# A change to a kernel

A Trainium2 kernel in raw Bass. Each change is traced through the code before it is run; then its result is given, and at the end why.

## The inputs

From the reference program:

~~~python
D_MODEL = 1024
BATCH = 1
SEQ = 256
DEPTH = 1
DEC_BATCH = 8
DEC_SEQ = 1
PAST_LEN = 2048
PAGE_SIZE = 128
MLA_HEADS = 8
Q_LORA = 256
KV_LORA = 128
QK_NOPE = 128
QK_ROPE = 64
V_HEAD = 128
ROPE_THETA = 10000.0
ATTN_SCALE = (QK_NOPE + QK_ROPE) ** -0.5
Q_BLOCK = 128
GLA_HEADS = 4
GLA_DK = 128
GLA_DV = 256
GLA_RANK = 16
GLA_TAU = 16.0
GLA_CHUNK = 64
N_MEM = 256
MEM_HEADS = 4
MEM_HEAD_DIM = 128
N_EXPERTS = 32
TOP_K = 4
D_FF = 1024
SWIGLU_LIMIT = 7.0
SWIGLU_ALPHA = 1.702
EPS = 1e-6
MLA_V_WIDTH = MLA_HEADS * V_HEAD
GLA_K_WIDTH = GLA_HEADS * GLA_DK
GLA_V_WIDTH = GLA_HEADS * GLA_DV
MEM_WIDTH = MEM_HEADS * MEM_HEAD_DIM
IN_SPLITS = (Q_LORA, KV_LORA, QK_ROPE, GLA_K_WIDTH, GLA_K_WIDTH, GLA_V_WIDTH, GLA_V_WIDTH, GLA_RANK, D_MODEL, D_MODEL)
D_IN = Q_LORA + KV_LORA + QK_ROPE + 2 * GLA_K_WIDTH + 2 * GLA_V_WIDTH + GLA_RANK + 2 * D_MODEL
kernel_name = "hybrid_mla_gla_moe_decode_step"
~~~

The reference program's inputs, by name, type and shape:

~~~text
x_prompt: float32 [1, 256, 1024]
x_sample: float32 [8, 1, 1024]
cache_kv_latent: float32 [1, 160, 128, 128]
cache_k_rope: float32 [1, 160, 128, 64]
state_gla: float32 [1, 8, 4, 128, 256]
cache_mem_k: float32 [1, 8, 256, 4, 128]
cache_mem_v: float32 [1, 8, 256, 4, 128]
page_table: int32 [8, 16]
mem_prompt: float32 [1, 256, 1024]
g_attn: float32 [1, 1024]
w_in: float32 [1, 1024, 5584]
g_q: float32 [1, 256]
g_kv: float32 [1, 128]
w_uq: float32 [1, 256, 1536]
w_uk: float32 [1, 128, 8, 128]
w_uv: float32 [1, 128, 8, 128]
w_a2: float32 [1, 16, 512]
b_a: float32 [1, 512]
g_gla: float32 [1, 256]
w_o_mla: float32 [1, 1024, 1024]
w_o_gla: float32 [1, 1024, 1024]
w_out: float32 [1, 1024, 1024]
g_mem: float32 [1, 1024]
w_mk: float32 [1, 1024, 512]
w_mv: float32 [1, 1024, 512]
g_cross: float32 [1, 1024]
w_mq: float32 [1, 1024, 512]
w_mo: float32 [1, 512, 1024]
g_ffn: float32 [1, 1024]
w_router: float32 [1, 1024, 32]
b_router: float32 [1, 32]
w_gate_up: float32 [1, 32, 1024, 2048]
b_gate_up: float32 [1, 32, 2048]
w_down: float32 [1, 32, 1024, 1024]
b_down: float32 [1, 32, 1024]
g_final: float32 [1024]
~~~

## The kernel

This version passes the check below. Parts that the changes do not touch are left out, as marked.

~~~python
from contextlib import ExitStack
import numpy as np
import concourse.bass as bass
from concourse import mybir
ALU = mybir.AluOpType
ACT = mybir.ActivationFunctionType
F32 = mybir.dt.float32
I32 = mybir.dt.int32
U32 = mybir.dt.uint32
AX = mybir.AxisListType.X
P = 128
D = 1024
KC = D // P
PROMPT, SAMPLE = 256, 8
T = PROMPT + SAMPLE
TILES = [(0, 128), (128, 128), (256, 8)]
H_MLA, NOPE, ROPE, LORA = 8, 128, 64, 128
H_GLA, DK, DV, CH = 4, 128, 256, 64
NCH = PROMPT // CH
H_MEM, NMEM = 4, 256
# ... lines 21 to 24 left out
EPS = 1e-6
# ... lines 26 to 31 left out
C_CQ, C_CKV, C_KR, C_GQ, C_GK, C_GV, C_GG, C_GA, C_ZM, C_ZG = 0, 256, 384, 448, 960, 1472, 2496, 3520, 3536, 4560
GAINS = {"g_attn": 0, "g_mem": 8, "g_cross": 16, "g_ffn": 24, "g_final": 32, "g_q": 40, "g_kv": 42, "g_gla": 43, "b_a": 45}
N_GAINS = 49
# ... lines 35 to 41 left out
A_NORMED, A_TABLE = 19840, 19840 + KC * T
# ... lines 43 to 85 left out
LIN = (["cq0", "cq1", "ckv", "kr", "rotk"] + [f"mk{h}" for h in range(4)] + ["mv0", "mv1"]
# ... lines 87 to 90 left out
       + [f"kv{n}" for n in range(8)] + ["gg6", "gg7", "spick"]
       + [f"go{n}" for n in range(4)]
       + [f"zm{c}" for c in range(8)] + [f"zg{c}" for c in range(8)]
       + [f"om{c}" for c in range(8)] + [f"og{c}" for c in range(8)] + [f"wo{c}" for c in range(8)]
# ... lines 95 to 103 stand in the diff
        + [n for u in range(16) for n in TURN_AT_UNIT.get(u, []) + [f"pt{u}"]]
        + ["ko0", "ko1"] + [f"gt{h}" for h in range(4)]
        + [f"xk{b}_{g}" for b in range(8) for g in range(2)] + ["xp0", "xp1", "xst", "xp2", "xp3"]
        + [f"hn{2 * tt + g}" for g in range(2) for tt in range(3)] + ["cwt"])
TI = {n: i for i, n in enumerate(TURN)}
RING = [("in_a", "kr"), ("mk", "mk3"), ("mv", "mv1"), ("uq", "qr7"), ("gv0", "gv3"), ("gq", "gq3"), ("gk", "gk3"), ("gv1", "gv7"),
        ("uv", "uv7"), ("gg0", "gg3"), ("gg1", "gg7"), ("zm0", "zm3"), ("zm1", "zm7"), ("zg0", "zg3"), ("zg1", "zg7"),
        ("om0", "om3"), ("om1", "om7"), ("og0", "og3"), ("og1", "og7"), ("wo0", "wo3"), ("wo1", "wo7"), ("mq", "mq3"), ("mo", "mo7")]
# ... lines 112 to 119 left out
def build(nc, ins, outs, consts, gains):
# ... lines 121 to 125 left out
    with ctx:
        sems = {}
        def S(name):
            if name not in sems:
                sems[name] = ctx.enter_context(nc.semaphore("s_" + name))
            return sems[name]
        def sb(name, n, dt=F32, p=P):
            return ctx.enter_context(nc.sbuf_tensor(name, [p, n], dt))
        B = [ctx.enter_context(nc.psum_tensor(f"bank{i}", [P, 512], F32)) for i in range(8)]
# ... lines 135 to 139 left out
        gT = sb("gains_t", N_GAINS)
        rstd2 = sb("rstd_two", T)[:].rearrange("p (o t) -> p o t", t=T)
        A = sb("arena", ARENA)
        normed = A[:, A_NORMED:A_NORMED + KC * T]
# ... lines 144 to 148 left out
        ident, ones = con("ident"), con("ones")
# ... lines 150 to 154 left out
        def view(o, n, b=None):
            v = A[:, o:o + n]
            return v if b is None else v.rearrange("p (a b) -> p a b", b=b)
# ... lines 158 to 161 left out
        h_T = resid[:].rearrange("p (c t) -> p c t", t=T)
        n_T = normed.rearrange("p (c t) -> p c t", t=T)
# ... lines 164 to 172 left out
        cq, ckvT, krT, rotk = small(2 * T, T), small(T), small(T), small(T)
        rstd = small(T, T)
# ... lines 175 to 192 left out
        def lin_bank(name):
            return B[LI[name] % 4]
# ... lines 195 to 198 left out
        def turn_bank(name):
            return KEY_BANKS[turn_bank_number(TI[name])]
        def turn_sem(name):
            return S("turned_by_dve" if TI[name] % 2 == 0 else "turned_by_act")
        def turned(eng, name):
            eng.wait_ge(turn_sem(name), TI[name] // 2 + 1)
        def lin_done(eng, name):
            eng.wait_ge(S("product_out"), LI[name] + 1)
        def lin_full(eng, name):
            eng.wait_ge(S("product_full"), LI[name] + 1)
# ... lines 209 to 215 stand in the diff
        x_tok = xview(0, 3072, D)
        m_tok = xview(3072, 2048, D)
# ... lines 218 to 223 stand in the diff
        o_past = xview(7728, 256, 128)
        att = [xview(6144 + 256 * i, 256) for i in range(2)]
        attT = [xview(6656 + 256 * i, 256, 128) for i in range(2)]
        nmx = xview(7168, 48)
        UNITS = [(h, qb, (qb + 1) * 128) for h in range(H_MLA) for qb in range(2)]
        gqT, gkT = view(15408, 1056, T), view(15408 + 1056, 1056, T)
        gla, gb = view(2048, 1056, T), view(2048 + 1056, 1056, T)
# ... lines 231 to 247 left out
        Kx = view(11520, 8192).rearrange("p (b t n) -> p b t n", b=8, t=2)
        KxT = [view(10496 + 1024 * b, 1024, NMEM) for b in range(8)]
        Vx = [xview(1024 * b, 1024, 512) for b in range(8)]
# ... lines 251 to 289 left out
        def hn_parts(i):
            tt, g = i // 2, i % 2
            n = TILES[tt][1]
            src = turn_bank(f"hn{i}")[0:n, :].rearrange("t (p k) -> t k p", k=KC)
            parts = [(0, 0, KC)] if tt < 2 else [(0, 0, 4), (32, 4, KC)]
# ... lines 295 to 298 left out
        def _(sp):
            def into(n, nk, cols):
                return slot(n)[:, 0:nk * cols].rearrange("p (c n) -> p c n", c=nk)
            trunk = {"in_a": (w_cols(w_in, 0, 448), 8, 448), "mk": (w_cols(w_mk, 0, 512), 8, 512), "mv": (w_cols(w_mv, 0, 512), 8, 512),
                     "uq": (w_cols(w_uq, 0, 1536), 2, 1536),
                     "uv": (w_uv[0].rearrange("r h v -> r (h v)")[:, None, :], 1, 1024),
                     "gq": (w_cols(w_in, C_GQ, 512), 8, 512), "gk": (w_cols(w_in, C_GK, 512), 8, 512),
                     "mq": (w_cols(w_mq, 0, 512), 8, 512), "mo": (w_cols(w_mo, 0, 1024), 4, 1024)}
            for half in range(2):
                for name, w, at in (("gv", w_in, C_GV), ("gg", w_in, C_GG), ("zm", w_in, C_ZM), ("zg", w_in, C_ZG),
# ... lines 309 to 318 stand in the diff
                elif before_in_slot(n):
                    lin_full(sp, RING[before_in_slot(n)[-1]][1])
# ... lines 321 to 329 stand in the diff
                sp.dma_start(slot(n).rearrange("p (c n) -> p c n", n=rows.shape[-1]), rows).then_inc(S(f"slot{n}_loaded"), 16)
            def gate_up_of(e, j):
                if isinstance(e, int):
                    return w_gate_up[0, e].rearrange("(p c) n -> p c n", p=P)[:, 2 * j:2 * j + 2, :]
# ... lines 334 to 366 left out
            lin_full(sp, last_reader[2])
            load_expert(2, gate_up_of(0, 2))
            lin_full(sp, "xs")
            load_expert(6, gate_up_of(0, 3))
            lin_full(sp, "xpv1")
            load_expert(4, gate_up_of(1, 0))
# ... lines 373 to 379 stand in the diff
            sp.wait_ge(S("turn_full"), TI["hn5"] + 1)
            for h in range(2):
                load_expert(DOWN_SLOT[h], down_of(0, h))
            loads_of_pass(0)
            sp.wait_ge(S("npass"), 1)
            npass = sp.value_load(whole[0:1, 0:1], min_val=1, max_val=MAX_PASS)
            with sp.If(npass > 1):
# ... lines 387 to 391 left out
            sp.wait_ge(S(f"slot{DOWN_SLOT[0]}_used"), npass * N_DOWN)
            r = GAINS["g_final"]
            sp.dma_start(g_rows, gains[r:r + KC, :].rearrange("(o c) p -> o (c p)", o=1).to_broadcast([P, D])).then_inc(S("g_rows"), 16)
            for tt, (t0, n) in enumerate(TILES):
                dst = y_prompt[0, t0:t0 + n, :] if tt < 2 else y_sample[:, 0, :]
                sp.wait_ge(S("y_rows_out"), tt + 1)
                sp.dma_start(dst, y_tok[0:n, tt, :]).then_inc(S("y_stored"), 16)
            sp.wait_ge(S("y_stored"), 48)
        @block.gpsimd
# ... lines 401 to 406 stand in the diff
            pool.dma_start(b_r[:], b_router).then_inc(S("small_loaded"), 16)
            lat_rows = cache_lat[0].rearrange("n (g t) r -> (n g) (t r)", g=16)
            rope_rows = cache_rope[0].rearrange("n (g t) r -> (n g) (t r)", g=16)
# ... lines 410 to 435 left out
            for n in range(4, 16):
                pool.wait_ge(S("turn_full"), TI[f"K{n - 4}_2"] + 1)
                gather_past(n, True)
            for n in range(16):
                if n < 4:
                    pool.wait_ge(S("turn_full"), TI[f"K{n + 12}_2"] + 1)
# ... lines 442 to 455 left out
                store_state(b)
            pool.wait_ge(S("states_done"), 1)
            pool.dma_start(o_state_p[0, 0].rearrange("h k v -> k h v"), states[:, :, NCH - 1, :]).then_inc(S("state_p_out"), 16)
# ... lines 459 to 468 stand in the diff
            for j in range(4):
                pool.dma_start(b_gu[32 * j:32 * j + 32, :], b_gate_up[0, :, 512 * j:512 * j + 512]).then_inc(S("b_gate_up"), 16)
            pool.wait_ge(S("stored"), 16 * 7)
# ... lines 472 to 474 left out
        def _(pe):
            order = [0, 0]
            def open_bank(name):
                assert LIN[order[0]] == name, name
                order[0] += 1
                if LI[name] >= 4:
                    pe.wait_ge(S("product_out"), LI[name] - 3)
            def lin(name, parts, width, m=P):
                open_bank(name)
                for j, (l, r) in enumerate(parts):
                    mm = nc.tensor.matmul(lin_bank(name)[0:m, 0:width], l, r, start=(j == 0), stop=(j == len(parts) - 1))
                mm.then_inc(S("product_full"), 1)
            def turn(name, parts):
                assert TURN[order[1]] == name, name
                order[1] += 1
                i = TI[name]
                if i == KEY_TURNS[2]:
                    lin_done(pe, "own1")
                earlier = [j for j in range(i) if turn_bank_number(j) == turn_bank_number(i)]
                if earlier:
                    pe.wait_ge(turn_sem(name), earlier[-1] // 2 + 1)
                for at, src in parts:
                    k, m = src.shape[0], src.shape[-1]
                    r = src.base_partition()
                    mm = nc.tensor.transpose(turn_bank(name)[0:m, at:at + k], src, ident[r:r + k, r:r + k])
                mm.then_inc(S("turn_full"), 1)
            def norm(k, src, nchunk, width, groups=1):
                pe.wait_ge(S("squares"), squares_before(k) + 1)
                for g in range(groups):
                    for c in range(nchunk):
                        mm = nc.tensor.matmul(B[4 + g][:, 0:width], ones, src[:, (g * nchunk + c) * width:(g * nchunk + c + 1) * width],
                                              start=(c == 0), stop=(c == nchunk - 1))
                mm.then_inc(S("square_sums"), 1)
            def norm_chunk(k, c, width=T):
                pe.wait_ge(S("squares"), squares_before(k) + c + 1)
                mm = nc.tensor.matmul(B[4][:, 0:width], ones, squares[:, c * width:(c + 1) * width], start=(c == 0), stop=(c == KC - 1))
                if c == KC - 1:
# ... lines 512 to 556 stand in the diff
                lin(f"mv{t}", [(memT[:, k, t * P:(t + 1) * P], w("mv", 8, 512)[:, k, :]) for k in range(KC)], 512)
            norm(4, squares, 1, T)
            normed_done(pe, 3)
            w_ready(pe, "uq")
            for h in range(H_MLA):
                lin(f"qn{h}", [(w("uq", 2, 1536)[:, k, 192 * h:192 * h + 128], cq[:, k, :]) for k in range(2)], T)
# ... lines 563 to 580 left out
            for g in range(2):
# ... lines 582 to 587 left out
                mm.then_inc(S("product_full"), 1)
            turned(pe, "ckvt")
            for g in range(2):
# ... lines 591 to 594 left out
                mm.then_inc(S("product_full"), 1)
# ... lines 596 to 620 left out
            def turn_probs(g):
                pe.wait_ge(S("past_exp"), g + 1)
                for c in range(4):
                    turn(f"P{g}_{c}", [(128 * t, past[:, g, 512 * c + 128 * t:512 * c + 128 * t + 128]) for t in range(4)])
            for q in range(4):
                for j in range(4):
                    turn_keys(4 * q + j)
                turned(pe, f"K{4 * q + 3}_1")
                turned(pe, f"K{4 * q + 3}_2")
                for c in range(2):
# ... lines 631 to 636 stand in the diff
            early(1)
            lin_done(pe, "ga")
            for h in range(H_GLA):
                lin(f"la{h}", [(w_a2_sb[:, 128 * h:128 * h + 128], ga)], T)
# ... lines 641 to 673 left out
            def past_values(i):
# ... lines 675 to 684 left out
                mm.then_inc(S("product_full"), 1)
# ... lines 686 to 731 left out
            for tt in range(2):
                name = f"A{tt}"
                open_bank(name)
                for h in range(H_GLA):
                    for odd in range(2):
                        t0 = P * tt + CH * odd
                        mm = nc.tensor.matmul(lin_bank(name)[CH * odd:CH * odd + CH, CH * h:CH * h + CH], gkT[:, h, t0:t0 + CH],
                                              gqT[:, h, t0:t0 + CH], start=True, stop=True)
                mm.then_inc(S("product_full"), 1)
# ... lines 741 to 745 left out
            for h in range(H_GLA):
                for odd in range(2):
                    open_bank(f"kv{2 * h + odd}")
                for tt in range(2):
                    for odd in range(2):
# ... lines 751 to 753 left out
                        if tt == 1:
                            mm.then_inc(S("product_full"), 1)
# ... lines 756 to 761 left out
            mm.then_inc(S("product_full"), 1)
            pe.wait_ge(S("gla_scores"), 1)
            pe.wait_ge(S("states_done"), 1)
            for tt in range(2):
                for pair in range(2):
# ... lines 767 to 780 left out
                    mm.then_inc(S("product_full"), 1)
# ... lines 782 to 790 left out
            turned(pe, "gt2")
            turned(pe, "gt3")
            pe.wait_ge(S("gla_gated"), 2)
            for half in range(2):
                project([f"og{c}" for c in range(4 * half, 4 * half + 4)], f"og{half}", 8, 512, gla_out)
            pe.wait_ge(S("merged"), 8)
            for c in range(KC):
# ... lines 798 to 804 stand in the diff
            w_ready(pe, "mq")
            for h in range(4):
                open_bank(f"mq{h}")
                for k in range(KC):
                    if h == 0:
                        if k == KC - 1:
                            norm_chunk(5, k)
# ... lines 812 to 814 left out
                mm.then_inc(S("product_full"), 1)
# ... lines 816 to 827 left out
            def sample_scores():
# ... lines 829 to 832 left out
                for g in range(2):
                    for h in range(H_MEM):
                        for j in range(4):
                            a = 32 * (16 * g + 4 * j + h)
                            mm = nc.tensor.matmul(lin_bank("xs")[32 * j:32 * j + 32, 0:NMEM], xq_wide[:, a:a + 32], KxT[4 * g + j][:, h, :],
                                                  start=(g + h == 0), stop=(g + h == 4))
                mm.then_inc(S("product_full"), 1)
            def sample_values(g):
                open_bank(f"xpv{g}")
# ... lines 842 to 848 stand in the diff
            lin_done(pe, "mq1")
            memory_scores(0)
            memory_scores(1)
# ... lines 852 to 871 left out
            mm.then_inc(S("product_full"), 1)
# ... lines 873 to 889 left out
            for tt, (t0, n) in enumerate(TILES):
                open_bank(f"lt{tt}")
                nc.tensor.matmul(lin_bank(f"lt{tt}")[0:n, 0:NE + 1], rstd2[0:64, 0, t0:t0 + n], ident[0:64, 0:NE + 1], start=True, stop=False)
                nc.tensor.matmul(lin_bank(f"lt{tt}")[0:n, 0:NE], ones[0:1, 0:n], b_r[:], start=False, stop=True).then_inc(S("product_full"), 1)
# ... lines 894 to 899 left out
                nc.tensor.matmul(out, con("before"), take[:, tt, :], start=(tt == 0), stop=True)
            for tt in range(3):
                mm = nc.tensor.matmul(lin_bank("rk")[:, 3 * NE:4 * NE], ones, take[:, tt, :], start=(tt == 0), stop=(tt == 2))
            mm.then_inc(S("product_full"), 1)
# ... lines 904 to 938 left out
            def down_rows(n, p, e, at=None):
                pe.wait_ge(S("hT"), n + 1)
                pe.wait_ge(S("y_rows"), 2 * n + 4)
                for k in range(KC):
                    h, c = k // 4, k % 4
                    j = DOWN_SLOT[h] if at is None else at[h]
                    if c == 0:
                        pe.wait_ge(S(f"slot{j}_loaded"), 16 * (p * N_DOWN + e + 1 if at is None else (p + 1) * (NE // 2 + 1) + trunk_loads(j)))
# ... lines 947 to 1023 left out
            for c in range(KC):
                pe.wait_ge(S("added"), npass * (8 * NE // 2) + max(c - 1, 0))
                nc.tensor.matmul(B[5 + c % 2][:, 0:T], y_rows[:, 128 * c:128 * c + 128], wselT, start=True, stop=True).then_inc(S("scattered"), 1)
# ... lines 1027 to 1032 left out
        def _(act):
            order = [0]
            steps = [0]
            def link(ins):
                steps[0] += 1
                ins.then_inc(S("act_step"), 1)
                act.wait_ge(S("act_step"), steps[0])
            def out(name, dst, func=ACT.Copy, m=P, width=T, src=None, **kw):
                assert LIN[order[0]] == name, name
                order[0] += 1
                lin_full(act, name)
                nc.scalar.activation(dst, lin_bank(name)[0:m, 0:width] if src is None else src, func, **kw).then_inc(S("product_out"), 1)
            def gain(c, n, name):
                act.wait_ge(S("resid_added"), KC * n + c + 1)
                nc.scalar.activation(n_T[:, c, :], h_T[:, c, :], ACT.Copy, scale=gT[:, GAINS[name] + c:GAINS[name] + c + 1]).then_inc(S("gained"), 1)
            def turn_out(name, parts):
                assert TI[name] % 2 == 1, name
                act.wait_ge(S("turn_full"), TI[name] + 1)
                for dst, m, (a, b) in parts:
                    ins = nc.scalar.copy(dst, turn_bank(name)[0:m, a:b])
                ins.then_inc(S("turned_by_act"), 1)
# ... lines 1054 to 1074 stand in the diff
            for t in range(2):
                out(f"mv{t}", memv[:, t, :], width=512)
            root(4, rstd)
            for h in range(H_MLA):
                out(f"qn{h}", big2[:, h, :])
            for h in range(H_MLA):
                out(f"qr{h}", big3[0:64, h, :], m=ROPE)
# ... lines 1082 to 1103 left out
            def past_exp(g):
                act.wait_ge(S("past_bias"), g + 1)
                nc.scalar.activation(past_own[:, g:g + 1], past_max[:, g, 4:5], ACT.Exp, bias=past_bias[:, g:g + 1], scale=ATTN_SCALE)
                nc.scalar.activation(past[:, g, :], past[:, g, :], ACT.Exp, bias=past_bias[:, g:g + 1], scale=ATTN_SCALE,
                                     accum_out=past_sum[:, g:g + 1]).then_inc(S("past_exp"), 1)
# ... lines 1109 to 1123 left out
            def early(*numbers):
                for n in numbers:
                    if n < len(EARLY):
                        group, c = EARLY[n][:2], int(EARLY[n][2])
                        dst = {"gv": gvT, "gq": gqT, "gk": gkT}[group]
# ... lines 1129 to 1136 left out
            def decay_step(u):
# ... lines 1138 to 1147 left out
                if u == 7:
                    nc.scalar.activation(ge[:, :, PROMPT:T], gla[:, :, PROMPT:T], ACT.Exp, scale=1.0 / 16).then_inc(S("decays"), 1)
# ... lines 1150 to 1152 left out
                if u == 9:
                    nc.scalar.activation(gb[:, :, 0:PROMPT], gb[:, :, 0:PROMPT], ACT.Exp, scale=-1.0 / 16).then_inc(S("k_factors"), 1)
            def rows_of_unit(u):
                for name in TURN_AT_UNIT.get(u, []):
                    if TI[name] % 2:
                        if name == "ks":
                            dst, m = ks_tok, 8
                        else:
                            n = int(name[1])
                            c, g = n // 2, n % 2
                            dst, m = (v_tok[:, c, 512 * g:512 * g + 512], P) if n < 4 else (vs_tok[:, 512 * g:512 * g + 512], 8)
                        turn_out(name, [(dst, m, (0, 512))])
            def unit_exp(u):
                kw = UNITS[u][2]
                act.wait_ge(S("shifted"), u + 1)
                nc.scalar.activation(att[u % 2][:, 0:kw], att[u % 2][:, 0:kw], ACT.Exp, bias=nmx[:, u:u + 1],
                                     accum_out=nmx[:, 16 + u:17 + u]).then_inc(S("exped"), 1)
# ... lines 1170 to 1175 left out
            for u in range(16):
# ... lines 1177 to 1181 left out
                for name in AT_UNIT.get(u, []):
# ... lines 1183 to 1187 left out
                    else:
                        out(name, big2[:, :, PROMPT + 4 * i:PROMPT + 4 * i + 4],
                            src=lin_bank(name)[:, 0:32].rearrange("p (j h) -> p h j", j=4))
# ... lines 1191 to 1195 left out
            nc.scalar.activation(gla_junk[:, 0:DV], SCORE_BANK[:, 0:DV], ACT.Square, accum_out=gla_sum[:, 8:9]).then_inc(S("o_sample_squared"), 1)
# ... lines 1197 to 1203 left out
            nc.scalar.activation(o_smp, SCORE_BANK[:, 0:DV], ACT.Copy, scale=gla_scale[:, 8:9]).then_inc(S("o_sample"), 1)
# ... lines 1205 to 1212 left out
            out("spick", gla_out.rearrange("p (h j) t -> p j h t", j=2)[:, :, :, PROMPT:T],
                src=lin_bank("spick")[:, 0:64].rearrange("p (j h b) -> p j h b", j=2, h=H_GLA))
            for n in range(4):
                tt, pair = n // 2, n % 2
                lin_full(act, f"go{n}")
                for j in range(2):
                    i = 2 * n + j
                    nc.scalar.activation(gla_junk[:, DV * i:DV * i + DV], lin_bank(f"go{n}")[:, DV * j:DV * j + DV], ACT.Square,
                                         accum_out=gla_sum[:, i:i + 1]).then_inc(S("gla_squared"), 1)
# ... lines 1222 to 1224 left out
            for c in range(KC):
                out(f"zm{c}", sig_zm[:, c, :], ACT.Sigmoid)
                if c == 3:
                    for h in range(H_GLA):
                        if TI[f"gt{h}"] % 2:
                            act.wait_ge(S("turn_full"), TI[f"gt{h}"] + 1)
                            for j in range(2):
                                ins = nc.scalar.activation(gla_out[:, 2 * h + j, 0:PROMPT], turn_bank(f"gt{h}")[:, DV * j:DV * j + DV], ACT.Copy,
                                                           scale=gT[:, GAINS["g_gla"] + j:GAINS["g_gla"] + j + 1])
                            ins.then_inc(S("turned_by_act"), 1)
# ... lines 1235 to 1278 left out
            def rows_out(g):
                for tt in range(3):
                    i = 2 * tt + g
                    if TI[f"hn{i}"] % 2:
                        act.wait_ge(S("turn_full"), TI[f"hn{i}"] + 1)
                        for dst, src in hn_parts(i):
                            ins = nc.scalar.copy(dst, src)
                        ins.then_inc(S("turned_by_act"), 1)
# ... lines 1287 to 1302 left out
            def gathered(g):
                act.wait_ge(S("gathered"), g + 1)
                for half in range(2):
                    nc.scalar.copy(xg[:, 4 * half:4 * half + 4, :].rearrange("p a b -> p (a b)"), B[2 + 3 * half][:]).then_inc(S("x_pair"), 1)
            def hidden_out(n):
                act.wait_ge(S("hidden_turned"), n + 1)
                nc.scalar.copy(hT.rearrange("p a b -> p (a b)"), B[3][:]).then_inc(S("hT"), 1)
            def sigmoid(n):
                act.wait_ge(S("gate"), n + 1)
                nc.scalar.activation(sg, gate, ACT.Sigmoid, scale=1.702).then_inc(S("sigmoid"), 1)
# ... lines 1313 to 1320 left out
            def expert_pair(q, p, first):
# ... lines 1322 to 1332 left out
                nc.scalar.copy(wselT, B[6][:, 0:T]).then_inc(S("weights_copied"), 1)
# ... lines 1334 to 1349 left out
            for g in range(2):
                for tt, (_, n) in enumerate(TILES):
                    i = 3 * g + tt
                    act.wait_ge(S("sum_rows"), i + 1)
                    nc.scalar.activation(y_junk[0:n, i, :], Y_BANK[tt][g][0:n, :], ACT.Square, scale=float(D ** -0.5),
                                         accum_out=y_mean[0:n, 2 * tt + g:2 * tt + g + 1]).then_inc(S("sum_squared"), 1)
            for tt, (_, n) in enumerate(TILES):
                act.wait_ge(S("inverse"), 7 + tt)
                nc.scalar.activation(y_mean[0:n, 6 + tt:7 + tt], y_mean[0:n, 6 + tt:7 + tt], ACT.Sqrt).then_inc(S("rstd"), 1)
            assert order[0] == len(LIN)
        @block.vector
        def _(dve):
            V = nc.vector
            steps = [0]
            def link(ins):
                steps[0] += 1
                ins.then_inc(S("dve_step"), 1)
                dve.wait_ge(S("dve_step"), steps[0])
            def turn_out(name, parts):
                assert TI[name] % 2 == 0, name
                dve.wait_ge(S("turn_full"), TI[name] + 1)
                for dst, m, (a, b) in parts:
                    ins = V.tensor_copy(dst, turn_bank(name)[0:m, a:b])
                ins.then_inc(S("turned_by_dve"), 1)
            def square(src, dst):
                V.tensor_tensor(dst, src, src, ALU.mult).then_inc(S("squares"), 1)
# ... lines 1376 to 1382 stand in the diff
                V.reciprocal(rs[:, :, 0:width], rs[:, :, 0:width]).then_inc(S("inverse"), 1)
                dve.wait_ge(S("rstd"), k)
                for c in range(nchunk * groups):
                    r = GAINS[gain] + c % nchunk
                    V.scalar_tensor_tensor(out=dst[:, c, :], in0=src[:, c, :], scalar=gT[:, r:r + 1], in1=rs[:, c // nchunk, 0:width],
                                           op0=ALU.mult, op1=ALU.mult).then_inc(S("normed"), 1)
            def inverse_of_mean(heads):
# ... lines 1390 to 1396 stand in the diff
            def flat(v):
                return v.rearrange("p a b -> p (a b)")
            def bc(v, shape):
                return v.to_broadcast(shape)
            V.memset(krT[64:128, :], 0.0)
# ... lines 1402 to 1425 stand in the diff
            lin_done(dve, "rotk")
            V.tensor_tensor(krT[0:64, :], krT[0:64, :], con("cos", 64), ALU.mult)
            link(V.tensor_tensor(rotk[0:64, :], rotk[0:64, :], con("sin", 64), ALU.mult))
            V.tensor_tensor(krT[0:64, :], krT[0:64, :], rotk[0:64, :], ALU.add).then_inc(S("k_roped"), 1)
            square(ckvT, squares[:, 0:T])
            scale_by_rms(4, ckvT[:, None, :], ckvT[:, None, :], "g_kv", 1, T, LORA, rstd)
            turn_out("mkt0", [(squares[:, 0:512], P, (0, 512))])
# ... lines 1433 to 1436 left out
            V.tensor_tensor(big3[0:64], big3[0:64], big5[0:64], ALU.add).then_inc(S("q_roped"), 1)
# ... lines 1438 to 1454 left out
            def past_offset(g):
# ... lines 1456 to 1458 left out
                V.tensor_scalar(past_bias[:, g:g + 1], past_bias[:, g:g + 1], ATTN_SCALE, None, ALU.mult).then_inc(S("past_bias"), 1)
# ... lines 1460 to 1463 left out
            def past_total(g):
                dve.wait_ge(S("past_exp"), g + 1)
                link(V.tensor_tensor(past_sum[:, g:g + 1], past_sum[:, g:g + 1], past_own[:, g:g + 1], ALU.add))
                V.reciprocal(past_inv[:, g:g + 1], past_sum[:, g:g + 1]).then_inc(S("past_inv"), 1)
            def past_out(g):
# ... lines 1469 to 1473 left out
                V.tensor_scalar(o_past[:, g, :], o_past[:, g, :], past_inv[:, g:g + 1], None, ALU.mult).then_inc(S("o_past"), 1)
# ... lines 1475 to 1489 left out
            def unit_scores(u):
                h, qb, kw = UNITS[u]
                dve.wait_ge(S("scores"), u + 1)
                if u >= 2:
                    dve.wait_ge(S("turn_full"), TI[f"pt{u - 2}"] + 1)
# ... lines 1495 to 1499 left out
            def unit_probs(u):
# ... lines 1501 to 1504 left out
                V.tensor_scalar(s, s, nmx[:, 32 + u:33 + u], None, ALU.mult).then_inc(S("probs"), 1)
# ... lines 1506 to 1509 left out
            def recurrence_step(u):
# ... lines 1511 to 1513 left out
                if u in (4, 5):
                    for h in (2 * u - 8, 2 * u - 7):
                        V.tensor_tensor_scan(gb[:, h, 0:PROMPT], con("carry"), gla[:, h, 0:PROMPT], 0.0, ALU.mult, ALU.add).then_inc(S("cumulated"), 1)
# ... lines 1517 to 1526 left out
                if u == 10:
                    lin_done(dve, "gk3")
                    dve.wait_ge(S("k_factors"), 1)
                    V.tensor_tensor(gtmp[:, :, pr], gtmp[:, :, pr], gkT[:, :, pr], ALU.mult).then_inc(S("gla_kout"), 1)
                if u == 11:
                    V.tensor_tensor(gkT[:, :, pr], gkT[:, :, pr], gb[:, :, pr], ALU.mult).then_inc(S("gla_qk"), 1)
                if u in (12, 13):
                    turned(dve, "ks")
                    for b in range(4 * u - 48, 4 * u - 44):
                        V.tensor_scalar(k_rows[:, b, :], ks_tok, ident[64:72, 64 + b:65 + b], None, ALU.mult).then_inc(S("k_rows"), 1)
# ... lines 1537 to 1539 left out
                for name in TURN_AT_UNIT.get(u, []):
                    if TI[name] % 2 == 0:
                        if name == "ks":
                            dst, m = ks_tok, 8
                        else:
                            n = int(name[1])
                            c, g = n // 2, n % 2
                            dst, m = (v_tok[:, c, 512 * g:512 * g + 512], P) if n < 4 else (vs_tok[:, 512 * g:512 * g + 512], 8)
# ... lines 1548 to 1555 left out
            for b in range(8):
# ... lines 1557 to 1560 left out
                for h in range(4):
                    ins = V.scalar_tensor_tensor(out=st[:, h, :], in0=st[:, h, :], scalar=ge[:, h, t:t + 1],
# ... lines 1563 to 1569 left out
            V.tensor_tensor(AT3, AT3, bc(con("upto")[:, None, :], [P, 8, CH]), ALU.mult).then_inc(S("gla_scores"), 1)
# ... lines 1571 to 1574 left out
            for c in range(1, NCH):
                for h in range(4):
                    ins = V.scalar_tensor_tensor(out=states[:, h, c, :], in0=states[:, h, c - 1, :], scalar=ge[:, h, CH * c + CH - 1:CH * c + CH],
# ... lines 1578 to 1595 left out
            for h in range(H_GLA):
                if TI[f"gt{h}"] % 2 == 0:
                    dve.wait_ge(S("turn_full"), TI[f"gt{h}"] + 1)
                    for j in range(2):
                        ins = V.scalar_tensor_tensor(out=gla_out[:, 2 * h + j, 0:PROMPT], in0=turn_bank(f"gt{h}")[:, DV * j:DV * j + DV],
# ... lines 1601 to 1707 left out
            for tt in range(3):
                ins = V.tensor_tensor(which[:, tt], bc(con("count")[:, None, 0:NE], each[:1] + each[2:]), bc(top_f[:, tt, :, None], each[:1] + each[2:]), ALU.is_equal)
# ... lines 1710 to 1719 left out
            for tt in range(3):
                ins = V.tensor_tensor(which[:, tt], which[:, tt], bc(e4[:, tt, :, None], each[:1] + each[2:]), ALU.mult)
# ... lines 1722 to 1805 left out
            def rows_of_result(tt, n):
                dve.wait_ge(S("rstd"), 7 + tt)
                for g in range(2):
                    a = slice(512 * g, 512 * g + 512)
                    ins = V.scalar_tensor_tensor(out=y_tok[0:n, tt, a], in0=Y_BANK[tt][g][0:n, :], scalar=y_mean[0:n, 6 + tt:7 + tt],
# ... lines 1811 to 1823 left out
def kernel(**inputs):
# ... lines 1825 to 1827 left out
    arrays, ins = {}, []
    for name in [n for n in _INS if n not in GAINS]:
        a = np.ascontiguousarray(inputs[name])
        arrays[f"in_{name}"] = a
        ins.append(nc.dram_tensor(f"in_{name}", a.shape, mybir.dt.from_np(a.dtype), kind="ExternalInput").ap())
    rows = np.concatenate([np.ascontiguousarray(inputs[name]).reshape(-1, P) for name in GAINS])
    arrays["in_gains"] = rows
    gains = nc.dram_tensor("in_gains", rows.shape, F32, kind="ExternalInput").ap()
# ... lines 1836 to 1842 left out
~~~

## The check

Each version is built for the chip and then run in the instruction-level simulator with its race detector on. The run must end, and the outputs must be finite and agree with the reference within bounds. A version can fail by a data race, a semaphore race, a deadlock, NaN or inf, wrong values, a read of memory that it has not written, or a refusal by the build. The simulator fills memory that was never written with NaN and refuses most reads of bytes that still belong to an earlier tile.

## Change 1, to the kernel above

~~~diff
--- before.py
+++ after.py
@@ -95,9 +95,9 @@
        + [f"mq{h}" for h in range(4)] + ["xs", "xh0", "xh1", "xh2", "xpv0", "xpv1", "xh3", "xpick"]
        + [f"mo{c}" for c in range(8)] + ["lg", "lt0", "lt1", "lt2", "rk"])
 LI = {n: i for i, n in enumerate(LIN)}
-NORM_CHUNKS = {1: KC, 2: KC, 3: 2, 4: 1, 5: 0, 6: 0}
-BY_CHUNK = (1, 2, 5, 6)
-TURN = ([f"x{c}" for c in range(8)] + ["gains0", "gains1", "uk0", "uk1"] + [f"m{c}" for c in range(8)]
+NORM_CHUNKS = {1: 1, 2: 0, 3: 2, 4: 1, 5: 0, 6: 0}
+BY_CHUNK = (5, 6)
+TURN = (["gains0", "gains1"] + [f"m{c}" for c in range(8)] + ["uk0", "uk1"]
         + ["mkt0", "mkt1", "ckvt", "krt"]
         + [f"K{n}_{g}" for n in range(12) for g in range(3)] + [f"P0_{c}" for c in range(4)]
         + [f"K{n}_{g}" for n in range(12, 16) for g in range(3)] + [f"P1_{c}" for c in range(4)]
@@ -209,7 +209,7 @@
         def normed_done(eng, k, c=None):
             eng.wait_ge(S("normed"), sum(NORM_CHUNKS[j] for j in range(1, k)) + (NORM_CHUNKS[k] if c is None else c + 1))
         def squares_before(k):
-            return sum(KC if j in BY_CHUNK else 1 for j in range(1, k))
+            return sum(KC if j in BY_CHUNK else 1 for j in range(3, k))
         def w_ready(eng, name):
             n = RI[name]
             eng.wait_ge(S(f"slot{RING_SLOT[n]}_loaded"), 16 * (len(before_in_slot(n)) + 1))
@@ -218,6 +218,9 @@
         memT = xview(5120, 2048, NMEM)
         gain_rows = view(4160 + 512, 128)
         wuk = view(10496, 1024)
+        X_BANK = [B[i] for i in (0, 1, 2, 3, 7, 4, 5, 6)]
+        row_sums = view(14806, 5)
+        square_junk = [view(a, 1024) for a in (8384, 9408, 16432, 17456, 11520)]
         lat = [xview(1024 * i, 1024, 128) for i in range(4)]
         rop = [xview(4096 + 512 * i, 512) for i in range(4)]
         pv = xview(7216, 512, 128)
@@ -309,10 +312,10 @@
                                     ("om", w_o_mla, 0), ("og", w_o_gla, 0), ("wo", w_out, 0)):
                     trunk[f"{name}{half}"] = (w_cols(w, at + 512 * half, 512), 8, 512)
             sp.dma_start(C[:], consts[:, 0:KEPT]).then_inc(S("units_loaded"), 16)
+            sp.dma_start(gain_rows[0:N_GAINS, :], gains).then_inc(S("gains_loaded"), 16)
             for tt, (t0, n) in enumerate(TILES):
                 src = x_prompt[0, t0:t0 + n, :] if tt < 2 else x_sample[:, 0, :]
                 sp.dma_start(x_tok[0:n, tt, :], src).then_inc(S("x_loaded"), 16)
-            sp.dma_start(gain_rows[0:N_GAINS, :], gains).then_inc(S("gains_loaded"), 16)
             for n, (name, _) in enumerate(RING):
                 if name == "zm0":
                     sp.wait_ge(S("kv_sample"), 8)
@@ -321,9 +324,9 @@
                 src, nk, cols = trunk[name]
                 sp.dma_start(into(RING_SLOT[n], nk, cols), src).then_inc(S(f"slot{RING_SLOT[n]}_loaded"), 16)
                 if name == "in_a":
+                    sp.dma_start(m_tok, mem_prompt[0].rearrange("(t p) d -> p t d", p=P)).then_inc(S("mem_loaded"), 16)
                     sp.dma_start(table, consts[:, KEPT:]).then_inc(S("const_loaded"), 16)
                     sp.dma_start(wuk, w_uk[0].rearrange("r h n -> r (h n)")).then_inc(S("uk_loaded"), 16)
-                    sp.dma_start(m_tok, mem_prompt[0].rearrange("(t p) d -> p t d", p=P)).then_inc(S("mem_loaded"), 16)
             def load_expert(n, rows, used=None):
                 if used is not None:
                     sp.wait_ge(S(f"slot{n}_used"), used)
@@ -373,7 +376,7 @@
             load_expert(5, gate_up_of(1, 1))
             lin_full(sp, last_reader[0])
             load_expert(0, gate_up_of(1, 2))
-            sp.wait_ge(S("square_sums"), 6)
+            sp.wait_ge(S("square_sums"), 5)
             sp.wait_ge(S("stored"), 16 * 7)
             load_expert(7, gate_up_of(1, 3))
             lin_full(sp, "lg")
@@ -401,6 +404,7 @@
         def _(pool):
             pool.dma_start(pages[0:16, 0:8].bitcast(I32), page_table.rearrange("b j -> j b"), allow_slow_non_contiguous=True)\
                 .then_inc(S("pages_loaded"), 16)
+            pool.wait_ge(S("x_loaded"), 48)
             pool.dma_start(w_ga.rearrange("p (c n) -> p c n", c=KC), w_cols(w_in, C_GA, 16)).then_inc(S("small_loaded"), 16)
             pool.dma_start(w_a2_sb, w_a2[0]).then_inc(S("small_loaded"), 16)
             pool.dma_start(w_r.rearrange("p (c n) -> p c n", c=KC), w_router[0].rearrange("(c p) n -> p c n", p=P)).then_inc(S("small_loaded"), 16)
@@ -459,10 +463,10 @@
             pool.wait_ge(S("state_p_out"), 16)
             lin_full(pool, "og0")
             for b in range(8):
-                pool.dma_start(Kx[:, b], mem_k_in[0, b].rearrange("(t p) h d -> p t (h d)", p=P)).then_inc(S(f"xkeys{b}"), 16)
+                pool.dma_start(Kx[:, b], mem_k_in[0, b].rearrange("(t p) h d -> p t (h d)", p=P)).then_inc(S(f"memory{b}"), 16)
             lin_full(pool, "wo7")
             for b in range(8):
-                pool.dma_start(Vx[b], mem_v_in[0, b].rearrange("(t p) h d -> p t (h d)", p=P)).then_inc(S(f"xvalues{b}"), 16)
+                pool.dma_start(Vx[b], mem_v_in[0, b].rearrange("(t p) h d -> p t (h d)", p=P)).then_inc(S(f"memory{b}"), 16)
             lin_full(pool, "xpv0")
             pool.wait_ge(S("y_rows"), 4)
             pool.dma_start(y_rows[0:32, :], b_down[0]).then_inc(S("b_down"), 16)
@@ -512,45 +516,58 @@
                     mm.then_inc(S("square_sums"), 1)
             def w(name, nk, cols):
                 return slot(RING_SLOT[RI[name]])[:, 0:nk * cols].rearrange("p (c n) -> p c n", c=nk)
-            def project(names, ring_name, nk, cols, rhs, width=T, m=P, first=0, norm_of_rhs=None):
+            def project(names, ring_name, nk, cols, rhs, width=T, m=P, first=0):
                 w_ready(pe, ring_name)
                 for j, name in enumerate(names):
                     a = first + m * j
                     open_bank(name)
                     for k in range(nk):
-                        if norm_of_rhs is not None and j == 0:
-                            normed_done(pe, norm_of_rhs, k)
                         mm = nc.tensor.matmul(lin_bank(name)[0:m, 0:width], w(ring_name, nk, cols)[:, k, a:a + m], rhs[:, k, 0:width],
                                               start=(k == 0), stop=(k == nk - 1))
                     mm.then_inc(S("product_full"), 1)
             pe.wait_ge(S("units_loaded"), 16)
-            pe.wait_ge(S("x_loaded"), 48)
-            for c in range(KC):
-                turn(f"x{c}", [(t0, x_tok[0:n, tt, c * P:(c + 1) * P]) for tt, (t0, n) in enumerate(TILES)])
-                if c >= 3:
-                    norm_chunk(1, c - 3)
             pe.wait_ge(S("gains_loaded"), 16)
             turn("gains0", [(0, gain_rows[0:32, :])])
             turn("gains1", [(0, gain_rows[32:N_GAINS, :])])
-            for c in range(5, KC):
-                norm_chunk(1, c)
+            pe.wait_ge(S("x_loaded"), 48)
+            for c in range(KC):
+                if c >= 6:
+                    turned(pe, f"gains{c - 6}")
+                for tt, (t0, n) in enumerate(TILES):
+                    mm = nc.tensor.transpose(X_BANK[c][:, t0:t0 + n], x_tok[0:n, tt, c * P:(c + 1) * P], ident[0:n, 0:n])
+                mm.then_inc(S("x_turned"), 1)
+            def input_product(name, a, m):
+                pe.wait_ge(S("x_copied"), LI[name] + 1)
+                open_bank(name)
+                for k in range(KC):
+                    if name == "cq0":
+                        pe.wait_ge(S("x_gained"), k + 1)
+                    mm = nc.tensor.matmul(lin_bank(name)[0:m, 0:T], w("in_a", 8, 448)[:, k, a:a + m], n_T[:, k, :], start=(k == 0), stop=(k == KC - 1))
+                mm.then_inc(S("product_full"), 1)
+            w_ready(pe, "in_a")
+            input_product("cq0", 0, P)
+            input_product("cq1", P, P)
+            input_product("ckv", C_CKV, P)
+            pe.wait_ge(S("x_copied"), KC)
+            pe.wait_ge(S("rstd"), 1)
+            for tt, (t0, n) in enumerate(TILES):
+                mm = nc.tensor.matmul(B[4][:, t0:t0 + n], row_sums[0:n, tt:tt + 1].to_broadcast([n, P]), ident[0:n, 0:n], start=True, stop=True)
+            mm.then_inc(S("square_sums"), 1)
+            input_product("kr", C_KR, ROPE)
+            pe.wait_ge(S("mem_scaled"), 1)
+            for c in range(KC):
+                turn(f"m{c}", [(128 * t, m_tok[:, t, c * P:(c + 1) * P]) for t in range(2)])
             pe.wait_ge(S("pages"), 1)
             pe.wait_ge(S("const_loaded"), 16)
             nc.tensor.matmul(SCORE_BANK[:, 0:8], con("spread", 16), pages[0:16, 8:16], start=True, stop=True).then_inc(S("page_rows"), 1)
             pe.wait_ge(S("uk_loaded"), 16)
             for g in range(2):
                 turn(f"uk{g}", [(128 * j, wuk[:, (4 * g + j) * 128:(4 * g + j + 1) * 128]) for j in range(4)])
-            pe.wait_ge(S("mem_loaded"), 16)
-            for c in range(KC):
-                turn(f"m{c}", [(128 * t, m_tok[:, t, c * P:(c + 1) * P]) for t in range(2)])
-            project(["cq0", "cq1"], "in_a", 8, 448, n_T, norm_of_rhs=1)
-            for c in range(KC):
-                norm_chunk(2, c, NMEM)
-            project(["ckv"], "in_a", 8, 448, n_T, first=256)
-            lin("kr", [(w("in_a", 8, 448)[:, k, C_KR:C_KR + ROPE], n_T[:, k, :]) for k in range(KC)], T, ROPE)
             lin_done(pe, "kr")
             lin("rotk", [(con("rot", 64), krT[0:64, :])], T, ROPE)
-            project([f"mk{h}" for h in range(4)], "mk", 8, 512, memT, NMEM, norm_of_rhs=2)
+            turned(pe, "m6")
+            turned(pe, "m7")
+            project([f"mk{h}" for h in range(4)], "mk", 8, 512, memT, NMEM)
             norm(3, squares, 2, T)
             w_ready(pe, "mv")
             for t in range(2):
@@ -631,6 +648,7 @@
                     past_scores(2 * q, c)
                 if q == 2:
                     turn_probs(0)
+            normed_done(pe, 1)
             early(0)
             pe.wait_ge(S("small_loaded"), 64)
             lin("ga", [(w_ga[:, 16 * k:16 * k + 16], n_T[:, k, :]) for k in range(KC)], T, 16)
@@ -798,7 +816,7 @@
                 project([f"wo{c}"], f"wo{c // 4}", 8, 512, mla_out, first=128 * (c % 4))
                 if c >= 2:
                     norm_chunk(5, c - 2)
-                pe.wait_ge(S(f"xkeys{c}"), 16)
+                pe.wait_ge(S(f"memory{c}"), 16)
                 for g in range(2):
                     turn(f"xk{c}_{g}", [(NMEM * i + P * t, Kx[:, c, t, P * (2 * g + i):P * (2 * g + i) + P]) for i in range(2) for t in range(2)])
             norm_chunk(5, 6)
@@ -842,7 +860,7 @@
                 for t in range(2):
                     for j in range(4):
                         if t == 0:
-                            pe.wait_ge(S(f"xvalues{4 * g + j}"), 16)
+                            pe.wait_ge(S(f"memory{4 * g + j}"), 32)
                         mm = nc.tensor.matmul(lin_bank(f"xpv{g}")[32 * j:32 * j + 32, :], xsT[:, t, 32 * j:32 * j + 32],
                                               Vx[4 * g + j][:, t, :], start=(t == 0), stop=(t == 1))
                 mm.then_inc(S("product_full"), 1)
@@ -1054,21 +1072,35 @@
             def root(k, dst):
                 act.wait_ge(S("inverse"), k)
                 nc.scalar.activation(dst, dst, ACT.Sqrt).then_inc(S("rstd"), 1)
+            turn_out("gains1", [(gT[:, 32:N_GAINS], P, (0, N_GAINS - 32))])
+            turned(act, "gains0")
+            for c in range(KC):
+                act.wait_ge(S("x_turned"), c + 1)
+                nc.scalar.activation(n_T[:, c, :], X_BANK[c][:, 0:T], ACT.Copy, scale=gT[:, GAINS["g_attn"] + c:GAINS["g_attn"] + c + 1])\
+                    .then_inc(S("x_gained"), 1)
+            def square_rows(i, src, n):
+                nc.scalar.activation(square_junk[i][0:n, :], src, ACT.Square, scale=float(D ** -0.5), accum_out=row_sums[0:n, i:i + 1])\
+                    .then_inc(S("token_sums"), 1)
+            def root_of_rows(k, parts):
+                act.wait_ge(S("inverse"), k)
+                for cols, n in parts:
+                    ins = nc.scalar.activation(row_sums[0:n, cols], row_sums[0:n, cols], ACT.Sqrt)
+                ins.then_inc(S("rstd"), 1)
+            act.wait_ge(S("x_loaded"), 48)
+            for tt, (_, n) in enumerate(TILES):
+                square_rows(tt, x_tok[0:n, tt, :], n)
+            root_of_rows(1, [(slice(0, 2), P), (slice(2, 3), SAMPLE)])
+            act.wait_ge(S("mem_loaded"), 16)
+            for t in range(2):
+                square_rows(3 + t, m_tok[:, t, :], P)
+            root_of_rows(2, [(slice(3, 5), P)])
             for c in range(1, KC, 2):
-                turn_out(f"x{c}", [(h_T[:, c, :], P, (0, T))])
-            turn_out("gains1", [(gT[:, 32:N_GAINS], P, (0, N_GAINS - 32))])
-            act.wait_ge(S("square_sums"), 1)
+                act.wait_ge(S("turn_full"), TI[f"m{c}"] + 1)
+                nc.scalar.activation(memT[:, c, :], turn_bank(f"m{c}")[:, 0:NMEM], ACT.Copy, scale=gT[:, GAINS["g_mem"] + c:GAINS["g_mem"] + c + 1])\
+                    .then_inc(S("turned_by_act"), 1)
             turn_out("uk1", [(ukT[:, 512:1024], P, (0, 512))])
-            root(1, rstd)
-            for c in range(1, KC, 2):
-                turn_out(f"m{c}", [(memT[:, c, :], P, (0, NMEM))])
-            for c in range(2):
-                out(f"cq{c}", cq[:, c, :])
-            out("ckv", ckvT)
-            act.wait_ge(S("rope_cleared"), 1)
-            out("kr", krT[0:64, :], m=ROPE)
+            order[0] += 4
             out("rotk", rotk[0:64, :], m=ROPE)
-            root(2, rstd[:, :, 0:NMEM])
             for h in range(4):
                 out(f"mk{h}", memk[:, h, :], width=NMEM)
             root(3, rstd)
@@ -1376,7 +1408,7 @@
             def square_chunk(src, c, width):
                 V.tensor_tensor(squares[:, c * width:(c + 1) * width], src, src, ALU.mult).then_inc(S("squares"), 1)
             def scale_by_rms(k, src, dst, gain, nchunk, width, dim, rs, groups=1):
-                dve.wait_ge(S("square_sums"), k)
+                dve.wait_ge(S("square_sums"), k - 1)
                 for g in range(groups):
                     ins = V.tensor_scalar(rs[:, g, 0:width], B[4 + g][:, 0:width], 1.0 / dim, EPS, ALU.mult, ALU.add)
                 link(ins)
@@ -1390,7 +1422,7 @@
                 link(V.tensor_scalar(gla_scale[:, heads], gla_sum[:, heads], 1.0 / DV, EPS, ALU.mult, ALU.add))
                 V.reciprocal(gla_scale[:, heads], gla_scale[:, heads]).then_inc(S("gla_inverse"), 1)
             def inverse_of_squares(k, dim, rs):
-                dve.wait_ge(S("square_sums"), k)
+                dve.wait_ge(S("square_sums"), k - 1)
                 link(V.tensor_scalar(rs, B[4][:, 0:T], 1.0 / dim, EPS, ALU.mult, ALU.add))
                 V.reciprocal(rs, rs).then_inc(S("inverse"), 1)
                 dve.wait_ge(S("rstd"), k)
@@ -1402,24 +1434,42 @@
             V.memset(big3[64:128, :, :], 0.0).then_inc(S("rope_cleared"), 1)
             dve.wait_ge(S("pages_loaded"), 16)
             V.tensor_copy(pages[0:16, 8:16], pages[0:16, 0:8].bitcast(I32)).then_inc(S("pages"), 1)
+            turn_out("gains0", [(gT[:, 0:32], P, (0, 32))])
             for c in range(KC):
-                if c % 2 == 0:
-                    turn_out(f"x{c}", [(h_T[:, c, :], P, (0, T))])
-                turned(dve, f"x{c}")
-                square_chunk(h_T[:, c, :], c, T)
-            turn_out("gains0", [(gT[:, 0:32], P, (0, 32))])
+                dve.wait_ge(S("x_turned"), c + 1)
+                V.tensor_copy(h_T[:, c, :], X_BANK[c][:, 0:T]).then_inc(S("x_copied"), 1)
+            def inverse_of_rows_at_start(tiles, parts):
+                dve.wait_ge(S("token_sums"), tiles)
+                for cols, n in parts:
+                    ins = V.tensor_scalar(row_sums[0:n, cols], row_sums[0:n, cols], EPS, None, ALU.add)
+                link(ins)
+                for cols, n in parts:
+                    ins = V.reciprocal(row_sums[0:n, cols], row_sums[0:n, cols])
+                ins.then_inc(S("inverse"), 1)
+            def input_out(name, dst, m=P):
+                lin_full(dve, name)
+                V.tensor_tensor(dst, lin_bank(name)[0:m, 0:T], rstd2[0:m, 0, :], ALU.mult).then_inc(S("product_out"), 1)
+            inverse_of_rows_at_start(3, [(slice(0, 2), P), (slice(2, 3), SAMPLE)])
+            dve.wait_ge(S("square_sums"), 1)
+            link(V.tensor_copy(rstd2[:, 0, :], B[4][:, 0:T]))
+            input_out("cq0", cq[:, 0, :])
+            input_out("cq1", cq[:, 1, :])
+            input_out("ckv", ckvT)
+            inverse_of_rows_at_start(5, [(slice(3, 5), P)])
+            dve.wait_ge(S("rstd"), 2)
+            for t in range(2):
+                ins = V.tensor_scalar(m_tok[:, t, :], m_tok[:, t, :], row_sums[:, 3 + t:4 + t], None, ALU.mult)
+            ins.then_inc(S("mem_scaled"), 1)
+            input_out("kr", krT[0:64, :], ROPE)
+            for c in range(0, KC, 2):
+                dve.wait_ge(S("turn_full"), TI[f"m{c}"] + 1)
+                V.tensor_scalar(memT[:, c, :], turn_bank(f"m{c}")[:, 0:NMEM], gT[:, GAINS["g_mem"] + c:GAINS["g_mem"] + c + 1], None, ALU.mult)\
+                    .then_inc(S("turned_by_dve"), 1)
             dve.wait_ge(S("page_rows"), 1)
             for i in range(2):
                 V.tensor_scalar(idx[:, i, :], SCORE_BANK[:, 0:8], con("within")[:, i:i + 1], 2.0, ALU.add, ALU.mult).then_inc(S("idx"), 1)
             turn_out("uk0", [(ukT[:, 0:512], P, (0, 512))])
-            turned(dve, "gains1")
-            scale_by_rms(1, h_T, n_T, "g_attn", KC, T, D, rstd)
-            for c in range(KC):
-                if c % 2 == 0:
-                    turn_out(f"m{c}", [(memT[:, c, :], P, (0, NMEM))])
-                turned(dve, f"m{c}")
-                square_chunk(memT[:, c, :], c, NMEM)
-            scale_by_rms(2, memT, memT, "g_mem", KC, NMEM, D, rstd)
+            V.tensor_tensor(n_T, n_T, bc(rstd2, [P, KC, T]), ALU.mult).then_inc(S("normed"), 1)
             lin_done(dve, "cq1")
             square(flat(cq), squares[:, 0:2 * T])
             scale_by_rms(3, cq, cq, "g_q", 2, T, 256, rstd)
~~~

### Trace

1. Hunks in order.
 - `NORM_CHUNKS`, `BY_CHUNK`, `TURN`: norms 1 and 2 leave the chunked scheme; `x0..x7` leave `TURN`, and the `m` turns now precede the `uk` turns.
 - `squares_before` starts at 3.
 - `X_BANK`, `row_sums` (14806) and `square_junk` are new.
 - SP: gains load before x, memory before table, and `square_sums` waited at 5.
 - Pool: waits for `x_loaded`; `xkeys{b}` and `xvalues{b}` become one `memory{b}`.
 - PE: x transposes into all eight banks, products on unscaled rows, rstd by matmul, memory turned after scaling; waits on `memory{c}` at 16 and 32.
 - ACT: gained copies, row squares and roots, odd `m` turns; `order[0] += 4`.
 - DVE: x copies, row inverses, products scaled by `rstd2`, `n_T` scaled in place, and `k - 1` in two `square_sums` waits.

2. Counts. `square_sums`: the rstd matmul makes 1, norm 3 makes 2, norm 4 makes 3, norm 5 makes 4, norm 6 makes 5. The `k - 1` waits and SP's 5 fit. `squares`: `squares_before(3)` = 0, (4) = 1, (5) = 2, (6) = 10; DVE squares cq, then ckv, so these fit. `normed`: one increment for `n_T`, none for 2, two for cq, one for ckv; `normed_done(pe, 3)` asks 1 + 0 + 2 = 3. `inverse` and `rstd` reach 1 and 2 by the new row paths, then 3 by norm 3. All agree.

3. Turn parity. TI: gains0 = 0, gains1 = 1, m0..m7 = 2..9, uk0 = 10, uk1 = 11, mkt0 = 12. DVE takes gains0, the even m, then uk0; ACT takes gains1, the odd m, then uk1. Both follow PE's order. The old mkt0 was 20, also even, so later parities hold.

4. Do the start banks clash between writer and reader? The x transposes at c = 0..5 go to B0, B1, B2, B3, B7, B4; c = 6 and 7 go to B5 and B6 after `turned(pe, "gains0")` and `"gains1"`. The bank of each gains turn comes from unprinted `KEY_BANKS`; the two waits suit 5 and 6. `cq0` writes B0 after `x_copied` >= 1 and, for k = 0, `x_gained` >= 1, so both readers of B0 have finished. By k = 7 all eight gained copies are done. cq1, ckv and kr wait for `x_copied` 2, 3 and 4. The rstd matmul writes B4 after `x_copied` = 8. DVE copies B4 to `rstd2` before `mem_scaled`, and PE's m turns wait for that.

5. DVE and ACT both read `X_BANK[c]` after `x_turned` >= c + 1, with nothing between them. The Trainium skill (PSUM) says two engines on one bank and quadrant collide on the chip, reads against reads included. Does the check report it? It runs the simulator with a race detector, and two reads do not conflict over data; the printed lines do not show whether bank reads are policed. This is a live risk for a bank conflict, not a certainty.

6. Gain waits: DVE's `turned(dve, "gains1")` is removed. PE waits gains1 before c = 7, and DVE waits `x_turned` 8, so `g_q` in `gT` is written before DVE reads it. For `g_mem`, ACT waits gains0 before its gained copies, PE's cq0 waits those, and DVE's `lin_full(cq0)` follows: DVE's own write of gains0 is also complete.

7. rstd path. ACT sums the squares of three tiles; `token_sums` 3 releases DVE; EPS is added, linked, reciprocal taken, `inverse` 1; ACT roots, `rstd` 1. The stationary `row_sums[0:n, tt]` broadcast to [n, P] against `ident[0:n, 0:n]` gives rstd of token j in column j on all partitions. For tile 2 only 8 rows of column 2 are used, and only those are written. The memory sums use columns 3:5, disjoint from what PE reads.

8. In-place `n_T` scaling on DVE follows `input_out("kr")`, which waits the last PE product over the unscaled `n_T`; `early(0)` and `ga` wait `normed_done(pe, 1)`. `product_out`: four from DVE, then rotk from ACT, which needs `lin_done(pe, "kr")`; order is fixed. The removed `rope_cleared` wait is harmless for krT, since kr now comes from DVE itself and writes rows 0:64 beside a memset of 64:128.

9. Junk regions: 9408 + 1024 = 10432, below `wuk` at 10496, which ends at 11520 where the last junk starts. Other tenants (the `small` buffers, the base of `xview`, slots) are left out and stay open. The gather over x and memory rows follows `idx`, after `page_rows`, which PE issues behind every m turn.

10. Hang? PE needs `mem_scaled` before m0; DVE reaches it after `ckv` and `rstd` 2, and ACT gets there without waiting for m turns. kr is issued before the m turns. uk0 waits behind `page_rows` on DVE, and PE issues that before uk0. No cycle appears.

11. `memory{b}`. Pool, after `og0`, issues eight key DMAs, each +16 on `memory{b}`; after `lin_full(pool, "wo7")` it issues eight value DMAs, +16 on the same semaphores. PE's loop: `project([f"wo{c}"], ...)` first, then `pe.wait_ge(S(f"memory{c}"), 16)`. For c = 0..6 the wait comes before `wo{c+1}`, so it precedes wo7's `product_full`, and the value DMA cannot be in flight. For c = 7, PE raises `product_full` for wo7, and only then comes norm_chunk(5, 5) and the wait `memory7 >= 16`.

12. Does anything else hold Pool back at b = 7? The printed lines between the two loops contain only `lin_full(pool, "wo7")`; Pool never waits for the key load itself. So the value DMA into `Vx[7]` may increment `memory7` while PE still waits for the keys. The Trainium skill (DMA) says two DMAs on one engine are not ordered, and that in-flight DMAs sharing a semaphore can fill one another's count. The wait for 16 can be met by value increments or a mix, with `Kx[:, 7]` unlanded when xk7 is transposed. With separate `xkeys7` and `xvalues7` this could not happen. The later wait at 32 is a full total and is sound.

13. Forecast: the counts and the new start sequence hold. The sure fault is in `memory7`: an increment not ordered with a wait for 16, present on every schedule as a missing order even if the keys usually land early. It should be reported as a semaphore race. The shared bank reads of step 5 come second, since reporting them depends on the simulator.

Verdict before the run: it fails with a semaphore race (chance of passing: 19 in 100).

### Result

The version failed with a data race.

~~~text
PsumBankConflict: PSUM bank conflict (core 0): Activation READ(bank0) and the earlier DVE READ(bank0) both use PSUM bank 0, partitions 0-31, and nothing orders them: the earlier instruction is DVE instruction #5 and engine Activation is only synchronized with DVE instructions through #4.
Prior Instruction I-5790 : DVE TensorCopy wait:S[s_x_turned]>=1 out=[dt.float32@resid_set:[[2112, 128], [1, 264]]] in=[dt.float32@bank0_set:[[512, 128], [1, 264]]]  update:S[s_x_copied]++1
Current Instruction I-4853 : ACT Activation wait:S[s_x_turned]>=1 out=[dt.float32@arena_set+19840:[[25640, 128], [1, 264]]] in=[dt.float32@bank0_set:[[512, 128], [1, 264]], 0, dt.float32@gains_t_set:[[49, 128], [1, 1]], 0] func=ActivationFunctionType.Copy  update:S[s_x_gained]++1
~~~

## Trying a fix

Step 5 of the trace named this fault. DVE's `TensorCopy` and ACT's `Activation` both wait `s_x_turned` >= 1 and read bank 0; ACT is synchronized only through DVE #4, and the copy is #5. ACT must wait `x_copied`, which implies the turn. Steps 11 and 12 found the separate `memory7` slip, also mended.

~~~diff
--- before.py
+++ after.py
@@ -466,4 +466,5 @@
                 pool.dma_start(Kx[:, b], mem_k_in[0, b].rearrange("(t p) h d -> p t (h d)", p=P)).then_inc(S(f"memory{b}"), 16)
             lin_full(pool, "wo7")
+            pool.wait_ge(S("memory7"), 16)
             for b in range(8):
                 pool.dma_start(Vx[b], mem_v_in[0, b].rearrange("(t p) h d -> p t (h d)", p=P)).then_inc(S(f"memory{b}"), 16)
@@ -1076,5 +1077,5 @@
             turned(act, "gains0")
             for c in range(KC):
-                act.wait_ge(S("x_turned"), c + 1)
+                act.wait_ge(S("x_copied"), c + 1)
                 nc.scalar.activation(n_T[:, c, :], X_BANK[c][:, 0:T], ACT.Copy, scale=gT[:, GAINS["g_attn"] + c:GAINS["g_attn"] + c + 1])\
                     .then_inc(S("x_gained"), 1)
~~~

Each ACT read of `X_BANK[c]` now follows DVE's copy of the same bank, for all eight banks. DVE's copies wait on no gained copy, so no cycle arises. On Pool the value increments of `memory7` come after the key increments that PE counts; `memory0` to `memory6` are ordered by wo7. No count changes. The remaining risk is a clash in left-out bank maps or arena regions, such as a `square_junk` neighbour, hidden by the early stop. Chance of passing: 80 in 100.

The patched version passed the check.

The pass confirms that the ordered reads of `X_BANK[c]` clear the reported conflict; the patched version was not run on a chip. The patch cures the fault: ACT's read of each chunk follows DVE's. It gives up the overlap of the two reads of one chunk, which the bank rule forbids, and leaves the new start in place. Pool's wait on `memory7` was not tested alone, so it is not proven needed by a run.

## Why change 1 failed

The deciding rule is on the PSUM page of the Trainium skill: accesses of two engines to one bank and quadrant must be ordered, reads against reads included. Before the change each x turn had one reader of its bank, ACT or DVE by parity, and DVE squared the chunk from `h_T` after `turned(dve, f"x{c}")`.

A chip would be harmed where the two reads overlap: the page reports that a ScalarE read with a VectorE read raises `PSUM_COLLISION`, and colliding readers mostly get wrong data.

The trace in hindsight. Step 5 found the exact pair and cited the rule, then set it aside: "the printed lines do not show whether bank reads are policed". The page counts two engines' reads as a collision, which was reason to rank the fault first; it is also met at the first x chunk. Step 13 put it below `memory7`, which is reached only after wo7 and which it called "the sure fault". Its statement that "the new start sequence" holds was false, since the unordered bank reads are in that sequence. The verdict therefore named a semaphore race where the run reported a data race.

Step 4 said of B0 that "both readers of B0 have finished" before `cq0`. That holds, but it orders PE after the readers, not the readers against each other.

Steps 11 and 12 stand as reasoning: the value DMA's increments of `memory7` were ordered neither after PE's wait for 16 nor after the key increments which that wait counts. The patched version supplies the second order with Pool's own wait for 16. No run reported this fault.

To carry over. When a change lets two engines access the same PSUM bank and quadrant, look for a wait that orders the two accesses themselves, even if both are reads. A wait by each on one common increment does not order them. With several faults found, rank first the one the program meets first.
